# A change to a kernel

A Trainium2 kernel in raw Bass. Each change is traced through the code before it is run; then its result is given, and at the end why.

## The inputs

From the reference program:

~~~python
D_MODEL = 2048
BATCH = 1
SEQ = 256
DEPTH = 2
GRID_W = 64
CTX_LEN = 256
HD = 64
H_A = 8
D_A = H_A * HD
H_B = 12
HKV_B = 4
D_B = H_B * HD
KV_B = HKV_B * HD
H_C = 6
NOPE_C = 128
ROPE_DIM = 64
QK_C = NOPE_C + ROPE_DIM
V_C = 128
D_C = H_C * V_C
Q_LORA = 768
KV_LORA = 512
D_MIX = D_A + D_B + D_C
N_IN = 3 * D_A + D_B + 2 * KV_B + Q_LORA + KV_LORA + ROPE_DIM + D_MIX
NA_ROWS = 8
NA_COLS = 16
SW_WINDOW = 128
SW_BLOCK = 128
Q_BLOCK = 128
ROPE_BASE = 10000.0
ADA_SCALE = 0.5
EPS = 1e-6
NEG_INF = -1e30
DEPTH_2 = 1
N_META = 16
POOL_WIDTH = D_MODEL
POOL_WINDOWS = (2, 4, 8, 16)
N_POOL_GROUPS = len(POOL_WINDOWS)
POOL_GROUP = POOL_WIDTH // N_POOL_GROUPS
CONV_WIDTH = D_MODEL
CONV_K = 3
N_BRANCHES = 2
FFN_HIDDEN = ((8 * D_MODEL // 3 + 255) // 256) * 256
IN_PROJ_WIDTH = POOL_WIDTH + 3 * CONV_WIDTH + N_BRANCHES * D_MODEL
_drawn_inputs = setup_inputs
def setup_inputs(seed=0):
    out = dict(first_inputs(seed))
    for name, value in second_inputs(seed + 1).items():
        if name != "x":
            out[name + "_2"] = value
    return out
def setup_inputs(seed=0):
    import zlib
    import numpy as np
    out = dict(_drawn_inputs(seed))
    spreads = {}
    factors = {'norm_w': 8.0,
     'b_ada': 8.0,
     'qn_a': 8.0,
     'kn_a': 8.0,
     'rpb_a': 8.0,
     'qn_b': 8.0,
     'kn_b': 8.0,
     'sink_b': 8.0,
     'qa_norm': 8.0,
     'kva_norm': 8.0,
     'w_qb': 3.327,
     'qn_c': 8.0,
     'kn_c': 8.0,
     'norm_mix_g_2': 2.993,
     'b_gate_2': 8.0,
     'pool_scale_2': 47.021,
     'norm_ffn_g_2': 20.173,
     'norm_final_g_2': 7.772}
    for name, (base, spread) in spreads.items():
        noise = np.random.default_rng([zlib.crc32(name.encode()), seed]).standard_normal(out[name].shape)
        drawn = base * np.exp(spread * noise) if base else spread * noise
        out[name] = __import__('jax').numpy.asarray(drawn.astype(out[name].dtype))
    for name, factor in factors.items():
        out[name] = (out[name] * factor).astype(out[name].dtype)
    return out
~~~

## The kernel

This version passes the check below. Parts that the changes do not touch are left out, as marked.

~~~python
import concourse.bass as bass
import numpy as np
from concourse import mybir
F32 = mybir.dt.float32
F32R = mybir.dt.float32r
ALU = mybir.AluOpType
ACT = mybir.ActivationFunctionType
AXX = mybir.AxisListType.X
P = 128
D = 2048
DT = D // P
L = 256
# ... lines 13 to 52 left out
    at, out = 0, {}
# ... lines 54 to 65 left out
class Sig:
# ... lines 67 to 69 left out
    def up(self, *keys):
        self.n += self.step
        for k in keys:
            self.table[k if isinstance(k, tuple) else (k,)] = self.n
        return self.sem, self.step
    def at(self, *key):
        return self.sem, self.table[key] if Sig.known else 0
# ... lines 77 to 79 left out
    def then_inc(self, sem, step):
        return self
    def wait_ge(self, sem, n):
        return self
# ... lines 84 to 88 left out
    def __init__(self, kind, layer, index, kt, width, cols, n, x, pieces, source, ready=None):
        self.kind, self.layer, self.index, self.kt, self.width, self.cols = kind, layer, index, kt, width, cols
# ... lines 91 to 93 left out
        self.base = self.before = self.after = self.id = None
# ... lines 95 to 170 left out
class Plan:
    def __init__(self):
        self.steps, self.splits, self.groups, self.loads = [], [], [], []
        self.pending, self.turn, self.owner = [], 0, {0: None, 4: None}
        self.queue, self.at, self.left, self.keys, self.queries = [], 0, {}, {}, {}
        self.homes, self.before, self.more = [], [], []
    def add(self, *step):
        self.steps.append(step)
# ... lines 179 to 202 left out
        for g, after in zip(groups, groups[1:] + [None]):
# ... lines 204 to 217 left out
                while len(self.splits) < g.m0 + c + 1 + LEAD - opening - closing and self.at < len(self.queue):
                    self.split()
                if c == g.nch - 1 and after is not None and done == len(waiting):
                    g.after = after
                if c == g.ending:
                    self.add("ending", g)
                elif not closing:
                    self.add("chunk", g, c)
                self.last_chunk = g, c
                if opening:
                    self.split()
                if g.kind in ("wout", "wo", "down") and g.index == 2 and c == 0:
                    self.add("sqrt_table")
                upto = -(-(c + 1) * len(waiting) // g.nch)
                for p in waiting[done:upto]:
                    self.add("evac", *p)
                done = upto
                yield c
            self.pending = [(g, p) for p in range(g.pieces)]
        for g in groups:
            if g.after is not None:
                g.after.starts = False
    def latents(self, groups):
        for g in groups:
            g.base = 4 * self.turn
            self.turn ^= 1
            g.before = self.owner[g.base]
            if g.kind == "wqb" and g.index == 2 and g.n == L:
                g.base, g.before = g.base + 2, groups[0].before
            self.owner[g.base // 4 * 4] = g
        groups, last = groups[:-1], groups[-1]
        for g in groups:
            g.after, g.starts = None, True
            waiting, self.pending = self.pending, []
            halves = [(c, j) for c in range(g.nch) for j in range(2)]
            turn = len(halves) - 2 if g.n == L else len(halves) // 2
            made = 0
            for i, (c, j) in enumerate(halves):
                if j == 0 and g.ready == "cq":
                    for k in range(made, min(g.kt, 2 * c + 4)):
                        self.add("make", g, k)
                    made = min(g.kt, 2 * c + 4)
                if j == 0 and g.kind == "wqb" and (g.index == 1 or g.index == 2 and c == 0):
                    self.add("make_kv", g.layer, 3 * (g.index - 1) + c)
                self.add("half", g, c, j)
                if i == 0:
                    for p in waiting[:2]:
                        self.add("evac", *p)
                if i == turn:
                    for p in waiting[2:]:
                        self.add("evac", *p)
                while j == 0 and len(self.splits) < g.m0 + c + 1 + LEAD and self.at < len(self.queue):
                    self.split()
            self.pending = [(g, p) for p in range(g.pieces)]
        self.last_keys(last)
    def last_keys(self, g):
        waiting, self.pending = self.pending, []
        g.after, g.starts = None, True
        self.add("tile", g, 0, (0, 1))
        for p in waiting[:2]:
            self.add("evac", *p)
        self.add("key_square", g, 0)
        self.add("tile", g, 1, (0, 1))
        self.add("key_square", g, 1)
        for p in waiting[2:]:
            self.add("evac", *p)
# ... lines 284 to 296 stand in the diff
        for n in range(len(self.loads)):
            for a, b, more in self.more:
                if n == a:
                    turn = turn + more
                if n == b:
                    turn = [h for h in turn if h not in more]
            home = turn.pop(0)
            turn.append(home)
            self.homes.append(home)
            self.before.append(last.get(home))
            last[home] = n
    def flush(self):
        for p in self.pending:
            self.add("evac", *p)
        self.pending = []
    def mod_queue(self, groups):
        self.mods = [(g, c) for g in groups for c in range(8)]
    def mod(self, n=1):
        for _ in range(n):
            if self.mods:
                g, c = self.mods.pop(0)
                self.add("mod", g, c, len(self.loads))
                self.loads.append(("mod", g, c))
    def ada(self, g, c):
        self.add("ada", g, c, len(self.loads))
        self.loads.append(("ada", g, c))
def make_plan():
    pl = Plan()
    every = []
    layers = [layer_groups(l) for l in range(DEPTH)]
    mix, ffn = tail_groups()
    for first, second, third in layers:
        every += first + second + third
    every += mix + ffn
    pl.enqueue(every)
    pl.add("start")
    for k in range(DT):
        pl.add("square", "x", k)
    opening = layers[0][0]
    chunks = pl.chunks(opening, DT)
    for i in range(ADA_FIRST):
        for c in range(8):
            pl.ada(i, c)
            if c == 7:
                pl.add("ada_row", i)
            if i == 1 and c in (2, 6):
                pl.split()
            if i == 0 and c == 3:
                pl.add("mean", "x")
            if i == 0 and c == 5:
                pl.add("layer", 0, None)
            if c == 3 and i:
                pl.add("ada_turn", i - 1)
                if i % 2 == 0:
                    pl.add("scale", 0, i // 2 - 1)
            if c >= 4 and i and i % 2 == 0:
                pl.add("make", opening[0], 2 * i - 4 + c - 4)
            if i % 2 and i > 1 and (c == 1 or c == 5 and i < 7):
                next(chunks)
    pl.more.append((0, len(pl.loads), list(range(RAW, RAW + RAW_OPEN))))
    pl.add("ada_turn", ADA_FIRST - 1)
    pl.add("scale", 0, 3)
    for k in range(12, DT):
        pl.add("make", opening[0], k)
    pl.mod_queue(MOD_FIRST)
    pl.add("load_conditions", 0)
    for _ in chunks:
        g, c = pl.last_chunk
        if g.id == 1 and c == 2:
            pl.add("conditions", 0)
        if g.id > 1 or g.id == 1 and c >= 3:
            pl.mod(2 if g.kind == "z" and c % 4 == 0 else 1)
    assert not pl.mods
    for l, (first, second, third) in enumerate(layers):
        if l:
            pl.add("scale", l, None)
            pl.seam("layer", l)
            pl.mod_queue(MOD_LAST)
            chunks = pl.chunks(first)
            next(chunks)
            next(chunks)
            pl.add("load_conditions", 2)
            for _ in chunks:
                g, c = pl.last_chunk
                if g is first[1] and c == 4:
                    pl.add("conditions", 2)
                if g.id > first[1].id and (c % 2 or g.kind in ("kvb", "ka")):
                    pl.mod()
            assert not pl.mods
        pl.add("rq", l)
        pl.latents(second)
        keys = second[-1]
        pl.left[l], pl.keys[l], pl.queries[l] = pl.owner, keys, second[2]
        pl.turn, pl.owner = 1 - keys.base // 4, {0: None, 4: None}
        slots = slots_of(l)
        pl.add("load_gates", l)
        for s in range(len(slots)):
# ... lines 394 to 402 stand in the diff
            if s >= len(slots) - 3:
                pl.add("make", third[0], s - len(slots) + 3)
        chunks = pl.chunks(third, 3)
        for s in range(len(slots), len(slots) + 4):
            pl.add("att", l, slots, s)
            next(chunks)
        if l == 0:
            pl.mod_queue(MOD_SEAM)
            pl.add("load_conditions", 1)
        pl.add("attended", l, slots)
        for _ in chunks:
            g, c = pl.last_chunk
            if l == 0:
                if g.index == 0 and c == 6:
                    pl.add("conditions", 1)
                if g.index and (g.index < 3 or c < g.ending):
                    pl.mod(2 if g.index < 3 and c == 0 else 1)
        assert not pl.mods
        pl.flush()
    pl.seam("tail")
    pl.gemm(mix)
    pl.flush()
    pl.seam("ffn")
    pl.gemm(ffn)
    pl.flush()
    pl.add("final")
    pl.place_loads()
    return pl
def build(nc, d):
    pl = make_plan()
    S = {}
    def sig(name, step=1):
        S[name] = Sig(nc, name, step)
        return S[name]
    raw_in = [sig(f"raw_in{i}", 16) for i in range(max(pl.homes) + 1)]
    tile_done = sig("tile_done")
    hi, lo, used, ada_used = sig("hi"), sig("lo"), sig("used"), sig("ada_used")
    a_ev, v_ev, p_ev, e_ev = sig("a_ev"), sig("v_ev"), sig("p_ev"), sig("e_ev")
    scored, turned, valued = sig("scored"), sig("turned"), sig("valued")
    second_normed = sig("second_normed")
    maxed, normed, v_copied, a_copied, exped = (sig(n) for n in ("maxed", "normed", "v_copied", "a_copied", "exped"))
    y_made = sig("y_made")
    param_in, const_in, meta_in, rope_in = (sig(n, 16) for n in ("param_in", "const_in", "meta_in", "rope_in"))
    xo_in = {a: sig(f"xo_in{a}", 16) for a in (0, 6, 12)}
    cond_in = [sig(f"cond_in{t}", 16) for t in range(2)]
    bias_in = [sig(f"bias_in{t}", 16) for t in range(2)]
    z_out = [sig(f"z_out{m}", 16) for m in range(4)]
    z_in = [sig(f"z_in{m}", 16) for m in range(2)]
    xs_in = [sig(f"xs_in{j}", 16) for j in range(4)]
    x_out = sig("x_out", 16)
    out_out = [sig(f"out_out{j}", 16) for j in range(4)]
    place = [(nc.sbuf_base + 63) // 64 * 64]
    def region(nbytes):
        at = place[0]
        place[0] += (nbytes + 31) // 32 * 32
        assert place[0] <= nc.sbuf_usable_end, (place[0], nc.sbuf_usable_end)
        return at
    def sb(name, shape, dt, at):
        return nc.alloc_sbuf_tensor_at("sb_" + name, list(shape), dt, offset=at)
    def own(name, shape, dt=F32):
        return sb(name, shape, dt, region(4 * int(np.prod(shape[1:]))))
    const = own("const", [P, NCONST])
    param = own("param", [P, NPARAM])
    ada = own("ada", [P, 2 * 48, 2])
    amul = own("amul", [P, DT, 2])
    cond = own("cond", [P, DT, 32])
# ... lines 469 to 472 left out
    rq = own("rq", [P, 4, 4])
# ... lines 474 to 479 left out
    TB = 2048
# ... lines 481 to 494 left out
    VC = sb("vc", [P, 4, 768], F32, block + 6 * TB)
# ... lines 496 to 527 left out
    PS = nc.alloc_psum_tensor("ps", [P, 8, 512], F32)
# ... lines 529 to 662 left out
    def tensor_engine(PE):
# ... lines 664 to 681 left out
        def mean(tag, buf, first, last, *keys):
# ... lines 683 to 686 left out
            mm.then_inc(*e_ev.up(*keys))
# ... lines 688 to 795 left out
        def key_turn(g, t):
            _, q, r = keys_of(t)
            PE.wait_ge(*a_ev.at("read", g.id, t))
# ... lines 799 to 805 left out
        def evac(g, p):
# ... lines 807 to 814 left out
            elif g.kind in X_KINDS and g.kind != "va":
# ... lines 816 to 818 left out
                if g.kind == "wkvb":
                    key_turn(g, t)
# ... lines 821 to 823 left out
                PE.wait_ge(*a_ev.at("read", *key))
# ... lines 825 to 879 left out
        def values(l, slots, s):
# ... lines 881 to 887 left out
            if t.kind == "C":
                for h in range(2):
                    a = P * (2 * t.tile + h)
                    for i, kt in enumerate(kts):
                        mm = PE.matmul(PS[:, out_bank(l), 256 * h:256 * h + 256], VC[:, kt, a:a + P], pt_of(t, h)[:, i, :],
# ... lines 893 to 901 left out
        def att(l, slots, s):
            if s == 2:
                PE.wait_ge(*a_ev.at("pa", pl.keys[l].id, 1))
                PE.wait_ge(*v_ev.at("pv", pl.keys[l].id, 1))
            if s == 4:
                banks_left(pl.keys[l])
# ... lines 908 to 918 left out
        for st in pl.steps:
# ... lines 920 to 929 left out
            elif st[0] == "key_turn":
                key_turn(*st[1:])
# ... lines 932 to 951 left out
    def score_bank(l):
        return 4 - pl.keys[l].base
    def turn_bank(l, h):
        return pl.keys[l].base + h
    def out_bank(l):
        return pl.keys[l].base + 2
# ... lines 958 to 965 left out
    def scalar_engine(AC):
        def split(m):
# ... lines 968 to 974 left out
            AC.activation(whi[:, s, 0:width], raw_of(n)[:, 0:width], ACT.Copy).then_inc(*hi.up((g.id, c)))
        def ada_row(g):
# ... lines 977 to 979 left out
            AC.activation(arow, PS[:, ada_bank(g), :], ACT.Copy).then_inc(*a_ev.up(("arow", g)))
# ... lines 981 to 1008 left out
        def make_h(l, k):
# ... lines 1010 to 1020 left out
            AC.activation(hl[l][0][:, k, :], SC[:, 3 + i, :], ACT.Copy).then_inc(*a_ev.up(("h", l, k)))
        def make_hn(tag, k):
            n = N2 if tag == "hn_mix" else L
            AC.wait_ge(*v_ev.at("xs", tag, k))
            AC.activation(NH[:, k, NS - n:], T2[:, 4 + k % 2, 0:n], ACT.Copy).then_inc(*a_ev.up((tag, k)))
        def evac(g, p):
# ... lines 1027 to 1037 left out
            elif g.kind == "va":
                if p == 0:
                    AC.wait_ge(*v_ev.at("mod", MOD_LAST[-1] if l else MOD_FIRST[-1], 7))
                if p < 4:
                    AC.activation(VA[:, p, :], PS[:, g.base + p, :], ACT.Copy).then_inc(
# ... lines 1043 to 1052 left out
            elif g.kind == "u":
# ... lines 1054 to 1058 left out
                AC.activation(T2[:, 4 * (p % 2), 16 + N2 - g.n:16 + N2], PS[:, g.base + p, 0:g.n], ACT.Copy).then_inc(
                    *a_ev.up(("u", k), *([("free", gid)] if p == 3 else [])))
                AC.wait_ge(*v_ev.at("pool_sum", k))
                AC.activation(PH[:, k, 0:L], T2[:, 4 * (p % 2) + 3, 0:L], ACT.Copy).then_inc(*a_ev.up(("pooled", k)))
            elif g.kind == "gc":
                if g.index:
                    AC.wait_ge(*v_ev.at("conv_read", g.index - 1))
                for m in range(4):
                    ins = AC.activation(CV[:, m, META - 2:N2], PS[:, g.base + m, 0:g.n], ACT.Copy)
                ins.then_inc(*a_ev.up(("gc", g.index), ("free", gid)))
            elif g.kind == "gb":
                k = 4 * g.index + p
                AC.wait_ge(*v_ev.at("conv_y", k))
                AC.activation(CHI[:, k, 0:L], T3[:, p % 2, 0:L], ACT.Copy).then_inc(*a_ev.up(("conv", k)))
# ... lines 1073 to 1086 left out
            elif g.kind == "mix":
                k = 4 * g.index + p
                AC.wait_ge(*v_ev.at("mix_y", k))
                AC.activation(PH[:, k, 0:L], T3[:, p % 2, 0:L], ACT.Copy).then_inc(*a_ev.up(("mixed", k)))
            elif g.kind == "ffn":
# ... lines 1092 to 1099 left out
                AC.activation(FH[:, f, 0:L], T3[:, p, 0:L], ACT.Copy).then_inc(*a_ev.up(("ffn", f)))
        def kpe(g, p):
            l = g.layer
            if p == 0:
                AC.activation(SC[:, 7, :], PS[:, g.base, :], ACT.Copy).then_inc(*a_ev.up(("kpt", l)))
                AC.wait_ge(*e_ev.at("kpt", l))
            t = p
            AC.activation(SC[:, 5, t * HD:(t + 1) * HD], PS[:, g.base, t * P:t * P + HD], ACT.Copy).then_inc(
# ... lines 1108 to 1112 left out
        def heads(g, p):
# ... lines 1114 to 1119 left out
            elif g.kind not in LATENT and p < nt:
# ... lines 1121 to 1124 left out
                if t % 2 in squared:
                    AC.wait_ge(*a_ev.at("read", *squared[t % 2]))
                squared[t % 2] = key
                if g.kind in ("ckv", "cq0"):
                    j = 2 if g.kind == "ckv" else 0
                    AC.activation(sq, src, ACT.Square, accum_out=rq[:, t, j:j + 1]).then_inc(*a_ev.up(("read", *key)))
                elif g.kind == "cq1":
                    AC.activation(sq[:, 0:256], src[:, 0:256], ACT.Square, accum_out=rq[:, t, 1:2])
                    AC.activation(sq[:, 256:512], src[:, 256:512], ACT.Square).then_inc(
                        *a_ev.up(("sqh", *key), ("read", *key)))
                elif g.kind == "kvb":
                    AC.activation(sq[:, 0:256], src[:, 0:256], ACT.Square).then_inc(*a_ev.up(("sqh", *key)))
                    AC.activation(VB[:, t, :], src[:, 256:512], ACT.Copy).then_inc(*a_ev.up(("read", *key)))
                else:
                    AC.activation(sq, src, ACT.Square).then_inc(*a_ev.up(("sqh", *key), ("read", *key)))
                if g.kind not in ("ckv", "cq0"):
# ... lines 1141 to 1143 left out
                    AC.activation(ssq[:, j, 0:n], ssq[:, j, 0:n], ACT.Sqrt, bias=C("eps"), scale=1.0 / HD).then_inc(
                        *a_ev.up(("root", *key)))
            t = p - 2
            if t >= 0:
                key = (g.id, t)
                b = PS[:, g.base + t, :]
                tok = slice(P * t, P * t + P)
                lat = t < 2
                free = [("free", g.id)] if t == nt - 1 else []
                AC.wait_ge(*e_ev.at("pb", *key))
                def out(tile, n, src, scale):
                    o = T[:, tile:tile + n, tok]
                    i = b[:, src * P:(src + n) * P].rearrange("p (a b) -> p a b", b=P)
                    if scale is None:
                        return AC.activation(o, i, ACT.Copy)
                    return AC.activation(o, i, ACT.Copy, scale=scale)
                if g.kind == "cq1" and l and t == 0:
                    AC.wait_ge(*x_out.at("out"))
                if g.kind == "cq0":
                    ins = out(T_CQ, 4, 0, None)
                elif g.kind == "ckv":
                    ins = out(T_CKV, 4, 0, None)
                elif g.kind == "cq1":
                    out(T_CQ + 4, 2, 0, None)
                    ins = out(T_QB + 4, 2, 2, None if lat else norm_tiles(l)["qb"][1])
                elif g.kind in ("qb", "kvb"):
                    tile, w_ = norm_tiles(l)[g.kind]
                    ins = out(tile, 2 if g.kind == "kvb" else 4, 0, None if lat else w_)
                elif g.kind in ("qa", "ka"):
                    if t == 0:
                        AC.wait_ge(*v_ev.at("mod", MOD_LAST[-1] if l else MOD_FIRST[-1], 7))
                    tile, w_ = norm_tiles(l)[g.kind]
                    ins = out(tile, 4, 0, w_)
                else:
                    if g.index == 0 and t == 0:
                        AC.wait_ge(*v_ev.at("cq_lo", l, 5))
                    ins = out(T_QN + 2 * g.index, 2, 0, wq[:, 4 * l + 2:4 * l + 3])
                ins.then_inc(*a_ev.up(("pa", *key), *free))
        def latent_heads(g, p):
            l, nt = g.layer, g.n // P
            if g.kind == "wkvb":
                if p == 0:
                    for t in range(nt):
                        key_square(g, t)
                    key_root(g, range(nt))
                elif p == 1:
                    key_make(g, range(nt))
                else:
                    key_turn(g, p - 2)
            elif p == 0:
                for t in range(nt):
                    sq, src = SC[:, t % 2, :], PS[:, g.base + t, :]
                    if t >= 2:
                        AC.wait_ge(*v_ev.at("summed", g.id, t - 2))
                    AC.activation(sq[:, 0:384], src[:, 0:384], ACT.Square).then_inc(
                        *a_ev.up(("sqh", g.id, t), ("read", g.id, t)))
                AC.wait_ge(*v_ev.at("ss", g.id))
                AC.activation(norms_of(g)[0], norms_of(g)[0], ACT.Sqrt, bias=C("eps"), scale=1.0 / QK_C).then_inc(
                    *a_ev.up(("root", g.id)))
        def key_square(g, t):
            if g.index == 2:
                AC.wait_ge(*(tile_done.at(g.id, t) if t < 3 else used.at("done", g.id)))
            AC.activation(keys_of(t)[0].rearrange("p (h c) -> p h c", c=P),
                          PS[:, g.base + t, :].rearrange("p (h c) -> p h c", c=256)[:, :, 0:P], ACT.Square).then_inc(
                *a_ev.up(("sqh", g.id, t)))
        def key_root(g, ts):
            AC.wait_ge(*v_ev.at("ss", g.id, ts[0]))
            v = norms_of(g)[0][:, ts[0]:ts[-1] + 1, :]
            AC.activation(v, v, ACT.Sqrt, bias=C("eps"), scale=1.0 / QK_C).then_inc(*a_ev.up(("root", g.id, ts[0])))
# ... lines 1213 to 1221 stand in the diff
                          PS[:, g.base + t, 0:2 * P].rearrange("p (a b) -> p a b", b=P), ACT.Copy,
                          scale=Pm("kn_n", g.layer)).then_inc(
                *a_ev.up(("pa", g.id, t), *([("free", g.id)] if t == 3 else [])))
        def conditions(i):
            for t in range(1 if i == 2 else 2):
                v = conditions_of(i, t)
                AC.wait_ge(*cond_in[t].at(i))
                AC.activation(v, v, ACT.Silu).then_inc(
                    *a_ev.up(*([("conditions", i)] if t or i == 2 else [])))
        def latent_roots(l):
            AC.wait_ge(*v_ev.at("rq_sum", l))
            AC.activation(rq[:, :, 0], rq[:, :, 0], ACT.Sqrt, bias=C("eps"), scale=1.0 / Q_LORA)
            AC.activation(rq[:, :, 2], rq[:, :, 2], ACT.Sqrt, bias=C("eps"), scale=1.0 / KV_LORA).then_inc(
                *a_ev.up(("rq_root", l)))
        def make_cq(l, k):
            n = L if l else 2 * L
            if k == 0:
                z_stored(AC, l)
            if k == 2:
                AC.wait_ge(*used.at("done", first_last[l].id))
            AC.activation(cq_parts(k)[0][:, 0:n], T[:, T_CQ + k, 0:n], ACT.Copy, scale=Pm("qa_norm", 6 * l + k)).then_inc(
                *a_ev.up(("cq", l, k)))
        def make_kv(l, k):
            AC.activation(ckv_parts(k)[0], T[:, T_CKV + k, :], ACT.Copy, scale=Pm("kva_norm", 4 * l + k)).then_inc(
                *a_ev.up(("ckv", l, k)))
        def make_y(l, j):
            n, y = L if l else 2 * L, Y_ORDER[j]
            if j == 0:
                AC.wait_ge(*valued.at(l, UNITS.index(("C", 2)), 0 if l else 1))
            AC.wait_ge(*y_made.at(l, *unit_of(l, y)))
            AC.activation(hl[l][0][:, j, 0:n], y_rows(y)[:, 0:n], ACT.Copy).then_inc(*a_ev.up(("y_hi", l, j)))
        def score(l, slots, s):
            t = slots[s]
            st_ = stat[:, s % 4, :, :]
            for h in range(2):
                p_ = p_of(t, h)
                AC.wait_ge(*maxed.at(l, s, h))
                if t.kind == "B":
                    p_ = p_and_sink(t, h)
                    AC.wait_ge(*p_ev.at("sink", l, s))
                AC.activation(p_, p_, ACT.Exp, bias=st_[:, 0, h:h + 1], scale=-1.0, accum_out=st_[:, 1, h:h + 1]).then_inc(*exped.up((l, s, h)))
        def att(l, slots, s):
            if 2 <= s < len(slots) + 2:
                t = slots[s - 2]
                AC.wait_ge(*turned.at(l, s - 2, 1))
                prior = pt_prior(t)
                if prior is not None:
                    AC.wait_ge(*valued.at(l, prior, t.stream))
                AC.activation(pt_of(t, 1)[:, :, P * t.qt:P * t.qt + P],
                              PS[:, turn_bank(l, 1), 0:t.nk].rearrange("p (a b) -> p a b", b=P), ACT.Copy).then_inc(
                    *a_copied.up((l, s - 2)))
        for st in pl.steps:
            if st[0] == "start":
                AC.wait_ge(*param_in.at("in"))
                AC.wait_ge(*p_ev.at("cond0"))
                a0 = PARAM["cond"][0]
                AC.activation(cond[:, :, 0:2], param[:, a0:a0 + 2 * DT].rearrange("p (a b) -> p a b", b=2),
                              ACT.Silu).then_inc(*a_ev.up(("cond",)))
                AC.wait_ge(*const_in.at("in"))
            elif st[0] == "split":
                split(st[1])
            elif st[0] == "square":
                square("x", st[2])
            elif st[0] == "ada_row":
                ada_row(st[1])
            elif st[0] == "layer":
                if st[2] is not None:
                    split(st[2])
                root("x" if st[1] == 0 else 0)
            elif st[0] in ("tail", "ffn"):
                split(st[1])
                root(1 if st[0] == "tail" else "wo")
            elif st[0] == "final":
                root("down")
            elif st[0] == "make":
                g, k = st[1:]
                if g.ready == "h":
                    make_h(g.layer, k)
                elif g.ready == "cq":
                    make_cq(g.layer, k)
                elif g.ready == "y":
                    make_y(g.layer, k)
                else:
                    make_hn(g.ready, k)
            elif st[0] == "make_kv":
                make_kv(*st[1:])
            elif st[0] == "conditions":
                conditions(st[1])
            elif st[0] == "sqrt_table":
                AC.activation(ssq[:, 7, 0:1], C("eps"), ACT.Sqrt)
            elif st[0] == "evac":
                evac(*st[1:])
            elif st[0] == "score":
                score(*st[1:])
            elif st[0] == "att":
                att(*st[1:])
            elif st[0] == "rq":
                latent_roots(st[1])
            elif st[0] == "key_square":
                key_square(*st[1:])
            elif st[0] == "key_root":
# ... lines 1323 to 1328 stand in the diff
                AC.activation(ssq[:, 7, 1:2], C("eps"), ACT.Exp)
    def pt_prior(t):
        back = 2 if t.layer else 1
        return t.unit - back if t.unit >= back else None
    def unit_of(l, y):
        return next(u for u, unit in enumerate(UNITS) if y in rows_of(*unit)), 0 if l else 1
    def finished(slots, s):
        if s >= 4:
            t = slots[s - 4]
            if t.ends_unit or t.kind == "C" and t.ends_stream:
                return t
        return None
    def vector_engine(VE):
        def mine(ins, *keys):
            return ins.then_inc(*v_ev.up(*keys))
        def split(m):
            g, c, n = pl.splits[m]
            s = m % RING
            width = min(g.kpc, g.kt - c * g.kpc) * g.width
            VE.wait_ge(*hi.at(g.id, c))
            if g.kind == "kpe":
                v = whi[:, s, 0:width].rearrange("p (a b) -> p a b", b=P)[:, :, HD:P]
                w_ = raw_of(n)[:, 0:width].rearrange("p (a b) -> p a b", b=P)[:, :, HD:P]
                VE.tensor_tensor(v, w_, v.bitcast(F32), ALU.subtract).then_inc(*lo.up((g.id, c)))
                return
            VE.tensor_tensor(wlo[:, s, 0:width], raw_of(n)[:, 0:width], whi[:, s, 0:width].bitcast(F32),
                             ALU.subtract).then_inc(*lo.up((g.id, c)))
        def ada_add(g):
            VE.wait_ge(*e_ev.at("ada", g))
            if g == 0:
                VE.wait_ge(*param_in.at("in"))
            m = 4 * ADA_ORDER[g]
            a0 = PARAM["b_ada"][0] + m
            for t in range(2):
                ins = VE.tensor_tensor(ada[:, m:m + 4, t], PS[:, ada_bank(g), t:8:2], param[:, a0:a0 + 4],
                                       ALU.add)
            ins.then_inc(*v_ev.up(("ada", g)))
        def mod(g, c, n):
            i, (m, half) = part_of(g), divmod(c, 2)
            VE.wait_ge(*raw_in[pl.homes[n]].at(n))
            if c == 0 and g == (MOD_FIRST, MOD_SEAM, MOD_LAST)[i][0]:
                VE.wait_ge(*a_ev.at("conditions", i))
            j = 4 * ADA_ORDER[g] + m
            for t in range(streams_of(g)):
                first = ada[:, j, t:t + 1] if half else Pm("b_ada", j)
                made = raw_of(n) if t else products_of(g)
                if t == 0 and (c or g - 1 in (MOD_FIRST, MOD_SEAM, MOD_LAST)[i]):
                    VE.wait_ge(*v_ev.at("half", *((g, c - 1) if c else (g - 1, 7)), t))
                elif half:
                    VE.wait_ge(*v_ev.at("half", g, c - 1, t))
                VE.tensor_tensor_reduce(made, raw_of(n), conditions_of(i, t)[:, CH * half:CH * half + CH], 1.0,
                                        first, ALU.mult, ALU.add, ada[:, j, t:t + 1]).then_inc(
                    *v_ev.up(("half", g, c, t), *([("mod", g, c)] if t == streams_of(g) - 1 else []),
                             *([("ada", g)] if c == 7 else [])))
        def square(k):
            acc, bufs = squares_of("x")[0:2]
            if k:
                VE.wait_ge(*a_ev.at("sq", "x", k))
                if k > 1:
                    VE.wait_ge(*v_ev.at("sq", "x", k - 1))
                VE.tensor_tensor(acc, acc, bufs[k % 2], ALU.add).then_inc(*v_ev.up(("sq", "x", k)))
        def last_squares(tag, k):
            acc, bufs, n = squares_of(tag)[0:3]
            k -= 1
            if k < DT - 4 or k > DT - 3:
# ... lines 1394 to 1559 left out
        def heads(g, p):
# ... lines 1561 to 1565 left out
                latent_heads(g, p)
            elif g.kind not in LATENT and p < nt:
                t = p
                key = (g.id, t)
                sq, q, r = SC[:, t % 2, :], SC[:, 2 + t % 3, :], SC[:, 5 + t % 2, :]
                src = PS[:, g.base + t, :]
                j = 1 + (g.id * 4 + t) % 6
                lat = t < 2
                if t >= 3:
                    VE.wait_ge(*e_ev.at("pb", g.id, t - 3))
                if g.kind in ("ckv", "cq0"):
                    VE.wait_ge(*a_ev.at("read", *key))
                    VE.tensor_copy(q, src).then_inc(*v_ev.up(("made", *key)))
                else:
                    a, n = heads_at[g.kind]
                    VE.wait_ge(*a_ev.at("sqh", *key))
                    if g.kind == "cq1":
                        VE.tensor_copy(q[:, 0:256], src[:, 0:256])
                    s3 = sq[:, a:a + n * HD].rearrange("p (h c) -> p h c", c=HD)
                    VE.tensor_reduce(ssq[:, j, 0:n], s3, AXX, ALU.add).then_inc(*v_ev.up(("ss", *key)))
                    VE.wait_ge(*a_ev.at("root", *key))
                    VE.reciprocal(ssq[:, j, 0:n], ssq[:, j, 0:n]).then_inc(*v_ev.up())
                    VE.wait_ge(*v_ev.last())
                    q3 = q[:, a:a + n * HD].rearrange("p (h c) -> p h c", c=HD)
                    i3 = src[:, a:a + n * HD].rearrange("p (h c) -> p h c", c=HD)
                    VE.tensor_tensor(q3, i3, ssq[:, j, 0:n].unsqueeze(2).to_broadcast([P, n, HD]), ALU.mult).then_inc(
                        *v_ev.up(("normed", *key), *([] if g.kind in rope_kind and lat else [("made", *key)])))
                    if g.kind in rope_kind and lat:
                        VE.wait_ge(*p_ev.at("swapped", *key))
                        w_ = rope[:, rope_kind[g.kind], 0, t * HD:(t + 1) * HD].unsqueeze(1).to_broadcast([P, n, HD])
                        VE.tensor_tensor(q3, q3, w_, ALU.mult).then_inc(*v_ev.up())
                        VE.wait_ge(*v_ev.last())
                        VE.tensor_tensor(q3, q3, r[:, 0:n * HD].rearrange("p (h c) -> p h c", c=HD), ALU.add).then_inc(
                            *v_ev.up(("made", *key)))
            t = p - 2
            if t >= 0:
                key = (g.id, t)
                free = [("free", g.id)] if t == nt - 1 else []
                if g.kind in LATENT:
                    VE.wait_ge(*a_ev.at("pa", *key))
                    o, i = query_rope(g.index)[:, P * t:P * t + P], PS[:, g.base + t, 2 * P:3 * P]
                    w_ = wq[:, 4 * l + 3:4 * l + 4]
                    ins = VE.tensor_copy(o, i) if t < 2 else VE.tensor_scalar(o, i, w_, None, ALU.mult)
                    ins.then_inc(*v_ev.up(("pv", *key), *free))
                elif free:
                    v_ev.table["free", g.id] = v_ev.n
        def key_square(g, t):
            VE.wait_ge(*a_ev.at("sqh", g.id, t))
            VE.tensor_reduce(norms_of(g)[0][:, t, :], keys_of(t)[0].rearrange("p (h c) -> p h c", c=P), AXX,
                             ALU.add).then_inc(*v_ev.up())
        def key_root(g, ts):
            n, tt = len(ts), slice(ts[0], ts[-1] + 1)
            one = norms_of(g)[0][:, tt, :]
            VE.wait_ge(*v_ev.last())
            VE.tensor_tensor(one, one, rq[:, tt, 3].unsqueeze(2).to_broadcast([P, n, 2]), ALU.mult).then_inc(*v_ev.up())
            VE.wait_ge(*v_ev.last())
            VE.tensor_tensor(one, one, sk[:, tt].unsqueeze(2).to_broadcast([P, n, 2]), ALU.add).then_inc(
                *v_ev.up(("ss", g.id, ts[0])))
        def key_make(g, ts):
            n, tt = len(ts), slice(ts[0], ts[-1] + 1)
            one, both = norms_of(g)
            VE.wait_ge(*a_ev.at("root", g.id, ts[0]))
            VE.reciprocal(one[:, tt, :], one[:, tt, :]).then_inc(*v_ev.up(("rs", g.id, ts[0])))
            VE.wait_ge(*v_ev.last())
            VE.tensor_tensor(both[:, tt, :], one[:, tt, :], rq[:, tt, 2].unsqueeze(2).to_broadcast([P, n, 2]),
# ... lines 1631 to 1637 stand in the diff
                    *v_ev.up(("made", g.id, t)))
        def key_turn(g, t):
            VE.wait_ge(*a_ev.at("pa", g.id, t))
            o, i = key_rope(g.index)[:, P * t:P * t + P], PS[:, g.base + t, 2 * P:3 * P]
            ins = VE.tensor_copy(o, i) if t < 2 else VE.tensor_scalar(o, i, Pm("kn_r", g.layer), None, ALU.mult)
            ins.then_inc(*v_ev.up(("pv", g.id, t), *([("free", g.id)] if t == 3 else [])))
        def latent_heads(g, p):
            l, nt = g.layer, g.n // P
            one, both = norms_of(g)
            def factor(t, n):
                return both[:, t, :].unsqueeze(2).to_broadcast([P, 2, n])
            if g.kind == "wkvb":
                if p == 0:
                    for t in range(nt):
                        key_square(g, t)
                    key_root(g, range(nt))
                elif p == 1:
                    key_make(g, range(nt))
                else:
                    key_turn(g, p - 2)
                return
            if p == 0:
                if g.index == 0:
                    latent_norms(l)
                for t in range(nt):
                    VE.wait_ge(*a_ev.at("sqh", g.id, t))
                    VE.tensor_reduce(one[:, t, :], SC[:, t % 2, 0:2 * QK_C].rearrange("p (h c) -> p h c", c=QK_C), AXX,
                                     ALU.add).then_inc(*v_ev.up(("summed", g.id, t)))
                VE.wait_ge(*v_ev.last())
                VE.tensor_tensor(one, one, rq[:, 0:nt, 1].unsqueeze(2).to_broadcast([P, nt, 2]), ALU.mult).then_inc(
                    *v_ev.up(("ss", g.id)))
                VE.wait_ge(*a_ev.at("root", g.id))
                VE.reciprocal(one, one).then_inc(*v_ev.up(("rs", g.id)))
                VE.wait_ge(*v_ev.last())
                VE.tensor_tensor(both, one, rq[:, 0:nt, 0].unsqueeze(2).to_broadcast([P, nt, 2]), ALU.mult).then_inc(
                    *v_ev.up())
                VE.wait_ge(*v_ev.last())
                return
            for t in range(nt):
                q, r = made_of(t)
                src = PS[:, g.base + t, :]
                s3 = src[:, 0:384].rearrange("p (h c) -> p h c", c=QK_C)
                q3 = q[:, 0:384].rearrange("p (h c) -> p h c", c=QK_C)
                if t < 2:
                    VE.tensor_tensor(q3, s3, factor(t, QK_C), ALU.mult).then_inc(*v_ev.up(("normed", g.id, t)))
                else:
                    VE.tensor_tensor(r[:, 0:P].rearrange("p (h c) -> p h c", c=HD), s3[:, :, P:QK_C], factor(t, HD),
                                     ALU.mult)
                    VE.tensor_tensor(q3[:, :, 0:P], s3[:, :, 0:P], factor(t, P), ALU.mult).then_inc(
                        *v_ev.up(("made", g.id, t)))
            for t in range(2):
                q, r = made_of(t)
                q3 = q[:, 0:384].rearrange("p (h c) -> p h c", c=QK_C)
                VE.wait_ge(*v_ev.at("normed", g.id, t))
                w_ = rope[:, 2, 0, t * HD:(t + 1) * HD].unsqueeze(1).to_broadcast([P, 2, HD])
                VE.tensor_tensor(r[:, P:2 * P].rearrange("p (h c) -> p h c", c=HD), q3[:, :, P:QK_C], w_,
                                 ALU.mult).then_inc(*v_ev.up())
                VE.wait_ge(*p_ev.at("swapped", g.id, t))
                VE.wait_ge(*v_ev.last())
                VE.tensor_tensor(r[:, 0:P], r[:, 0:P], r[:, P:2 * P], ALU.add).then_inc(*v_ev.up(("made", g.id, t)))
        def latent_norms(l):
            nt = 2 if l else 4
            VE.wait_ge(*a_ev.at("rq_root", l))
            VE.reciprocal(rq[:, :, 0], rq[:, :, 0]).then_inc(*v_ev.up())
            VE.reciprocal(rq[:, :, 2], rq[:, :, 2]).then_inc(*v_ev.up(("rckv", l)))
            VE.wait_ge(*v_ev.last())
            VE.tensor_tensor(rq[:, :, 1], rq[:, :, 0], rq[:, :, 0], ALU.mult).then_inc(*v_ev.up())
            VE.tensor_tensor(rq[:, :, 3], rq[:, :, 2], rq[:, :, 2], ALU.mult).then_inc(*v_ev.up())
# ... lines 1706 to 1767 left out
        for st in pl.steps:
            if st[0] == "start":
                VE.wait_ge(*param_in.at("in"))
                for l in range(DEPTH):
                    for j, (name, scale) in enumerate((("qn_a", HD ** -0.5), ("qn_b", HD ** -0.5),
                                                       ("qn_n", QK_C ** -0.5), ("qn_r", QK_C ** -0.5))):
                        VE.tensor_scalar(wq[:, 4 * l + j:4 * l + j + 1], Pm(name, l), float(scale), None, ALU.mult)
# ... lines 1775 to 1788 left out
            elif st[0] == "scale":
# ... lines 1790 to 1812 left out
            elif st[0] == "rq":
                VE.tensor_tensor(rq[:, :, 0], rq[:, :, 0], rq[:, :, 1], ALU.add).then_inc(*v_ev.up(("rq_sum", st[1])))
            elif st[0] == "key_square":
                key_square(*st[1:])
            elif st[0] == "key_root":
                key_root(*st[1:])
            elif st[0] == "key_make":
                key_make(*st[1:])
            elif st[0] == "key_turn":
                key_turn(*st[1:])
# ... lines 1823 to 1835 left out
    def pool_engine(PO):
# ... lines 1837 to 1845 left out
        def make_rope(l):
# ... lines 1847 to 1851 left out
            for kind, scale in ((0, HD ** -0.5), (2, QK_C ** -0.5)):
                v = rope[:, kind, :, :]
                PO.tensor_scalar(v, v, float(scale), None, ALU.mult).then_inc(*p_ev.up(("rope", l)))
            PO.wait_ge(*p_ev.last())
        def swap(dst, src, n, kind, t, *keys):
# ... lines 1857 to 1863 left out
            ins.then_inc(*p_ev.up(*keys))
# ... lines 1865 to 1878 left out
        def latent_heads(g):
            l, nt = g.layer, g.n // P
            if g.kind == "wkvb":
                key_make(g, range(nt))
# ... lines 1883 to 1888 left out
        def key_make(g, ts):
# ... lines 1890 to 1931 left out
        def load_bias(l, t):
            PO.wait_ge(*e_ev.at("pb", pl.keys[l].id, 3))
# ... lines 1934 to 1941 left out
        for st in pl.steps:
# ... lines 1943 to 1971 left out
            elif st[0] == "key_make":
                key_make(*st[1:])
            elif st[0] == "score":
                l, slots, s = st[1:]
                t = slots[s]
                if t.kind == "B":
                    if s == 2:
                        PO.wait_ge(*used.at("done", pl.keys[l].id))
# ... lines 1980 to 2092 left out
        at = 0
# ... lines 2094 to 2157 left out
~~~

## The check

Each version is built for the chip and then run in the instruction-level simulator with its race detector on. The run must end, and the outputs must be finite and agree with the reference within bounds. A version can fail by a data race, a semaphore race, a deadlock, NaN or inf, wrong values, a read of memory that it has not written, or a refusal by the build. The simulator fills memory that was never written with NaN and refuses most reads of bytes that still belong to an earlier tile.

## Change 1, to the kernel above

~~~diff
--- before.py
+++ after.py
@@ -284,13 +284,16 @@
         self.add("key_root", g, (0, 1))
         self.add("key_make", g, (0, 1))
         self.add("tile", g, 2, (0, 1))
+        self.add("key_square", g, 2)
+        self.add("key_root", g, (2,))
+        self.add("key_make", g, (2,))
         self.add("tile", g, 3, (0,))
-        self.add("key_turn", g, 0)
-        self.add("key_turn", g, 1)
+        for t in range(3):
+            self.add("key_turn", g, t)
         self.add("tile", g, 3, (1,))
-        self.add("key_square", g, 2)
         self.add("key_square", g, 3)
-        self.add("key_root", g, (2, 3))
+        self.add("key_values", g, 3)
+        self.add("key_root", g, (3,))
         self.add("exp_table")
     def place_loads(self):
         turn, last = list(range(RAW)), {}
@@ -394,9 +397,8 @@
             pl.add("score", l, slots, s)
             pl.add("att", l, slots, s)
             if s == 0:
-                pl.add("key_make", keys, (2, 3))
+                pl.add("key_make", keys, (3,))
             if s == 1:
-                pl.add("key_turn", keys, 2)
                 pl.add("key_turn", keys, 3)
             if slots[s].unit == 2 and slots[s].stream == 0:
                 pl.split()
@@ -1213,9 +1215,12 @@
         def key_make(g, ts):
             AC.wait_ge(*v_ev.at("rckv", g.layer))
             for t in ts:
-                AC.activation(VC[:, t, 2 * P * g.index:2 * P * g.index + 2 * P].rearrange("p (h c) -> p h c", c=P),
-                              PS[:, g.base + t, :].rearrange("p (h c) -> p h c", c=256)[:, :, P:256], ACT.Copy,
-                              scale=rq[:, t, 2:3]).then_inc(*a_ev.up(("read", g.id, t)))
+                if g.index < 2 or t < 3:
+                    key_values(g, t)
+        def key_values(g, t):
+            AC.activation(VC[:, t, 2 * P * g.index:2 * P * g.index + 2 * P].rearrange("p (h c) -> p h c", c=P),
+                          PS[:, g.base + t, :].rearrange("p (h c) -> p h c", c=256)[:, :, P:256], ACT.Copy,
+                          scale=rq[:, t, 2:3]).then_inc(*a_ev.up(("read", g.id, t)))
         def key_turn(g, t):
             AC.wait_ge(*e_ev.at("pb", g.id, t))
             AC.activation(HF[:, 2 * g.index:2 * g.index + 2, P * t:P * t + P],
@@ -1323,6 +1328,8 @@
                 key_root(*st[1:])
             elif st[0] == "key_make":
                 key_make(*st[1:])
+            elif st[0] == "key_values":
+                key_values(*st[1:])
             elif st[0] == "key_turn":
                 key_turn(*st[1:])
             elif st[0] == "exp_table":
@@ -1631,7 +1638,6 @@
                              ALU.mult).then_inc(*v_ev.up())
             VE.wait_ge(*v_ev.last())
             for t in ts:
-                VE.wait_ge(*a_ev.at("read", g.id, t))
                 VE.tensor_tensor(keys_of(t)[1].rearrange("p (h c) -> p h c", c=P),
                                  PS[:, g.base + t, :].rearrange("p (h c) -> p h c", c=256)[:, :, 0:P],
                                  both[:, t, :].unsqueeze(2).to_broadcast([P, 2, P]), ALU.mult).then_inc(
~~~

### Trace

1. The diff, hunk by hunk.
- `last_keys`: square, root and make of tile 2 move ahead of `("tile", g, 3, (0,))`; `key_turn` runs for t = 0, 1, 2 there; a new step `("key_values", g, 3)` follows `key_square` 3; `key_root` shrinks to `(3,)`. Touches banks `g.base + 2` and `g.base + 3`, `norms_of(g)`, `keys_of(t)`.
- `make_plan`: slot 0 makes `(3,)` only; slot 1 turns 3 only.
- ScalarE `key_make`: the copy into `VC` becomes `key_values(g, t)`, skipped for index 2, t = 3. It raises `a_ev ("read", g.id, t)`.
- ScalarE dispatch: a branch for `"key_values"`.
- VectorE `key_make`: the line `VE.wait_ge(*a_ev.at("read", g.id, t))` goes, for every group and every t.

2. What the removed wait ordered. ScalarE `key_values` reads `PS[:, g.base + t, :]` columns `P:256` of each 256, so 128..255 and 384..511. VectorE's multiply in `key_make` reads the same bank, columns 0..127 and 256..383. Both cover all 128 partitions. The wait put the VectorE read after the completed ScalarE read. Does another printed wait do that?

3. Group `wkvb` index 0, through `latent_heads`, t in 0..3. ScalarE order at p = 0: `key_square` 0, 1, 2, 3, then `key_root`, which raises `("root", g.id, 0)`. At p = 1: `AC.wait_ge(*v_ev.at("rckv", g.layer))`, then `key_values` 0, 1, 2, 3. If the root increment gives `a_ev` the value n, the four reads carry n+1 to n+4 at the earliest. VectorE at p = 1 waits `a_ev.at("root", g.id, ts[0])`, that is n, runs the reciprocal, waits `v_ev.last()`, multiplies into `both`, waits `v_ev.last()`, and then reads banks base+0 to base+3. Its highest `a_ev` wait is n, below every read.

4. The other direction: does ScalarE wait for VectorE's reads? Its only wait in `key_make` is `rckv`, raised in `latent_norms` during the first `wqb` group, long before `("made", g.id, t)`. So ScalarE's read of bank base+t and VectorE's read of bank base+t have no edge either way, for t = 0..3. Both engines are released by the same root: ScalarE starts four 256-element copies while VectorE does two tiny operations and then its four 256-element multiplies, so the streams run in the same window.

5. Is read against read, on disjoint columns, a fault? The Trainium skill, PSUM — Partial Sum Buffer, states that two different engines on one bank and quadrant at once raise `PSUM_COLLISION`, a ScalarE read with a VectorE read included, whether or not the columns are the same, and that colliding readers mostly get wrong data. Its rule is to guard by bank and quadrant. The pair in step 4 is such a conflict, with no semaphore between the two. It stands in index 0 and index 1, in both layers.

6. Last group, index 2. `key_make (0, 1)`: VectorE waits root at `ts[0] = 0`; ScalarE's `key_values` 0 and 1 come after that root. Unordered as in step 4. `key_make (2,)`: VectorE waits `("root", g.id, 2)`, and `key_values` 2 follows it on ScalarE; unordered again. `key_make (3,)` at slot 0: ScalarE issues `key_square` 3, `key_values` 3, then `key_root (3,)`. `("read", g.id, 3)` has a lower `a_ev` value than `("root", g.id, 3)`, which VectorE waits for, so `VE.wait_ge(*a_ev.at("root", g.id, ts[0]))` closes tile 3 alone.

7. Did the removed wait also guard the overwrite of the bank by TensorE? TensorE's `key_turn` keeps `PE.wait_ge(*a_ev.at("read", g.id, t))`, so the turn into the bank still follows ScalarE's read. Its remaining lines are left out. The destination `keys_of(t)[1]` is not defined in the printed lines either; whether it shares bytes with `keys_of(t)[0]`, the square's output is already consumed by the reduce that precedes the root.

8. New `key_values` 3: who wrote its inputs? Bank base+3 is complete once `used.at("done", g.id)` passes in `key_square` 3, the instruction in front of it on ScalarE. `rq[:, 3, 2:3]` is the reciprocal behind `rckv`, waited for in earlier `key_make` calls on the same engine. Its neighbour behind is the Sqrt of `key_root`, on `norms_of(g)[0]`, disjoint from `VC`. While it reads bank base+3, VectorE reduces `keys_of(3)[0]`; VectorE's PSUM read of that bank comes after the root. No conflict arises here. The key `("read", g.id, 3)` is still raised exactly once, since `key_make` skips it for index 2, t = 3.

9. Moved `key_square` 2: `tile_done.at(g.id, 2)` is raised by the `("tile", g, 2, (0, 1))` step just ahead of it in the plan. TensorE meanwhile writes bank base+3, a different bank from base+2. Deadlock? TensorE order: tile 2, tile 3 first half, turns 0, 1, 2, tile 3 second half. Turn 2 needs `("read", g.id, 2)`, which needs only tile 2 and root 2; root 2 needs `("ss", g.id, 2)`, which needs the reduce after `sqh` 2. ScalarE's turn t waits `e_ev ("pb", g.id, t)`, raised before the second half of tile 3, and `key_square` 3 waits for that second half. The printed chain has no cycle.

10. Shapes with one-element `ts`: `slice(2, 3)` and `slice(3, 4)` give `[P, 1, 2]`, and `rq[:, tt, 3].unsqueeze(2).to_broadcast([P, 1, 2])` matches. Table keys `("ss", g.id, 2)`, `("ss", g.id, 3)`, `("root", g.id, 2)`, `("root", g.id, 3)` each have one producer. The operands are SBUF and legal on both engines. GpSimd's `key_make` body is left out. `("free", g.id)` still rides on turn 3, and `att` at s = 4 calls `banks_left(pl.keys[l])`. No buffer is added, so space does not change.

11. Weighing. The reordering of steps 8 to 10 holds on the printed lines. The removed wait leaves ScalarE and VectorE reads of one PSUM bank unordered on every schedule, first in layer 0, `wkvb` index 0, bank `g.base + 0`, before any reordered step is reached. Wrong values would follow only from that collision. The forecast is a data race in the form of a PSUM bank conflict between `key_values` and VectorE's `key_make`.

Verdict before the run: it fails with a data race (chance of passing: 7 in 100).

### Result

The version failed with a data race.

~~~text
PsumBankConflict: PSUM bank conflict (core 0): DVE READ(ps) and the earlier Activation READ(ps) both use PSUM bank 0, partitions 0-31, and nothing orders them: the earlier instruction is Activation instruction #349 and engine DVE is only synchronized with Activation instructions through #348.
Prior Instruction I-25509 : ACT Activation wait:S[v_ev]>=300 out=[dt.float32@sb_vc_76_set:[[3072, 128], [1, 256]]] in=[dt.float32@ps_set+128:[[4096, 128], [256, 2], [1, 128]], 0, dt.float32@sb_rq_58_set+2:[[16, 128], [1, 1]], 0] func=ActivationFunctionType.Copy  update:S[a_ev]++1
Current Instruction I-30530 : DVE TensorTensor wait:S[v_ev]>=370 out=[dt.float32@sb_lo_f_67_set+2560:[[8192, 128], [1, 256]]] in=[dt.float32@ps_set:[[4096, 128], [256, 2], [1, 128]], dt.float32@sb_ssq_57_set+16:[[64, 128], [1, 2], [0, 128]]] op=AluOpType.mult  update:S[v_ev]++1
~~~

## Trying a fix

Steps 3 to 6 found this fault. Activation instruction #349 is the `key_values` read of bank 0 for tile 0; DVE, the `key_make` multiply, is synchronized only through #348, likely the root's Sqrt. The repair restores the per-tile read wait for every group.

~~~diff
--- before.py
+++ after.py
@@ -1639,4 +1639,5 @@
             VE.wait_ge(*v_ev.last())
             for t in ts:
+                VE.wait_ge(*a_ev.at("read", g.id, t))
                 VE.tensor_tensor(keys_of(t)[1].rearrange("p (h c) -> p h c", c=P),
                                  PS[:, g.base + t, :].rearrange("p (h c) -> p h c", c=256)[:, :, 0:P],
~~~

Each VectorE bank read now follows ScalarE's completed read of that tile. ScalarE's `key_values` needs no result of the same VectorE `key_make`, so no cycle arises; for the last tile the wait is already covered by its root. No space is added. The moved tile 2 work stays untested behind the first conflict: its earlier writes may reach bytes that left-out lines still read. That leaves a moderate risk. Chance of passing: 82 in 100.

The patched version passed the check.

The run confirms that the restored wait closes the conflict and that the moved steps pass with it; the patched version was not run on a chip. It cures the fault: VectorE's read of a bank follows ScalarE's. It gives up only the change's removal of that wait; for tile 3 of index 2 the root already gave the order. Placing the other `key_values` reads ahead of their roots on ScalarE, as the change does for tile 3 of index 2, would also put them under VectorE's wait on the root; that was not tried.

## Why change 1 failed

The deciding rule comes from the Trainium skill, PSUM — Partial Sum Buffer: two engines must not use one bank and quadrant unordered, even for two reads of disjoint columns. A chip can meet this fault too: where the two reads overlap, they raise `PSUM_COLLISION` and mostly return wrong data (not run on a chip). Before the change, the wait on `("read", g.id, t)` in VectorE's `key_make` protected these reads.

The trace in hindsight. Steps 3 to 5 decided it, and they hold. Steps 7 to 10 rested partly on left-out lines: TensorE's `key_turn`, `keys_of`, `norms_of`, where `tile_done` and `("pb", g.id, t)` are raised, GpSimd's `key_make`. The patched version keeps the reordering and passed, so the check found no deadlock or race there. The unordered pairs of step 6, tiles 0 to 2 of index 2, were not reached in the failing run; the restored wait covers them in the patched version.

To carry over. When a change drops a wait between two of TensorE, ScalarE and VectorE, check whether both use the same PSUM bank and quadrant, by read or by write and even at disjoint columns. Compare the highest remaining wait, in either direction, with the increment of the other engine's access, for every group and tile that calls the function.
